# A change to a kernel

A Trainium2 kernel in raw Bass. Each change is traced through the code before it is run; then its result is given, and at the end why.

## The inputs

From the reference program:

~~~python
D_MODEL = 1024
BATCH = 1
SEQ = 256
DEPTH = 2
MEM_LEN = 256
ROPE_THETA = 500000.0
ROPE_FRAC = 4
LN_EPS = 1e-5
NEG_INF = -1e30
DEEPNORM_ALPHA = (2 * DEPTH) ** 0.25
DEEPNORM_BETA = (8 * DEPTH) ** -0.25
A_HEADS = 4
A_QK_DIM = D_MODEL // 32
A_V_DIM = 2 * A_QK_DIM
A_QBLK = 128
B_HEADS = 6
B_HEAD_DIM = D_MODEL // 16
B_GROUPS = ((128, 1), (512, 4), (2048, 16))
C_HEADS = 4
C_K_DIM = 3 * D_MODEL // 64
C_V_DIM = 3 * D_MODEL // 32
C_GATE_RANK = 16
C_GATE_TAU = 16.0
C_CHUNK = 16
IN_SPLITS = (
    A_HEADS * 2 * A_QK_DIM, A_HEADS * 2 * A_QK_DIM, A_HEADS * A_V_DIM,
    B_HEADS * B_HEAD_DIM, B_HEADS * B_HEAD_DIM, B_HEADS * B_HEAD_DIM,
    C_HEADS * C_K_DIM, C_HEADS * C_K_DIM, C_HEADS * C_V_DIM, C_HEADS * C_V_DIM,
    C_GATE_RANK,
)
IN_BOUNDS = tuple(int(c) for c in np.cumsum((0,) + IN_SPLITS))
IN_COLS = IN_BOUNDS[-1]
VALUE_SLOTS = (2, 5, 8)
XA_HEADS = 4
XA_HEAD_DIM = D_MODEL // XA_HEADS
N_EXPERTS = 8
TOP_K = 2
F_MOE = 7 * D_MODEL // 2
~~~

The reference program's inputs, by name, type and shape:

~~~text
x: float32 [1, 256, 1024]
mem: float32 [1, 256, 1024]
positions: int32 [1, 256]
w_in: float32 [2, 1024, 3088]
lam_q1: float32 [2, 32]
lam_k1: float32 [2, 32]
lam_q2: float32 [2, 32]
lam_k2: float32 [2, 32]
diff_norm_g: float32 [2, 64]
gla_wa2: float32 [2, 16, 192]
gla_ba: float32 [2, 192]
gla_norm_g: float32 [2, 96]
w_out: float32 [2, 1024, 1024]
ln_mix_g: float32 [2, 1024]
ln_mix_b: float32 [2, 1024]
xa_wq: float32 [2, 1024, 1024]
xa_wkv: float32 [2, 1024, 2048]
xa_wo: float32 [2, 1024, 1024]
ln_xa_g: float32 [2, 1024]
ln_xa_b: float32 [2, 1024]
ffd_w13: float32 [1, 1024, 5632]
ffd_w2: float32 [1, 2816, 1024]
moe_router: float32 [1, 1024, 8]
moe_w13: float32 [1, 8, 1024, 7168]
moe_w2: float32 [1, 8, 3584, 1024]
ln_ffn_g: float32 [2, 1024]
ln_ffn_b: float32 [2, 1024]
~~~

## The kernel

This version passes the check below. Parts that the changes do not touch are left out, as marked.

~~~python
import math
from contextlib import ExitStack
import numpy as np
import concourse.bass as bass
from concourse import mybir
F32 = mybir.dt.float32
I32 = mybir.dt.int32
F32R = mybir.dt.float32r
ALU = mybir.AluOpType
ACT = mybir.ActivationFunctionType
AX = mybir.AxisListType.X
P = 128
D = 1024
S = 256
T = S // P
KC = D // P
N = 512
# ... lines 18 to 31 left out
F_DENSE = 2816
NE, F_MOE = 8, 3584
EXTRA = 3
# ... lines 35 to 37 left out
SPLIT_SLOTS = 3
# ... lines 39 to 56 left out
def high_homes():
    homes = {}
    turn = 0
    for l, n, g in SPLIT_HALVES:
# ... lines 61 to 64 left out
        elif n >= MIX_PANELS:
# ... lines 66 to 81 left out
MOE_PAIRS = F_MOE // N
ITEM_HALVES = 6 * MOE_PAIRS
# ... lines 84 to 91 stand in the diff
GSTEPS = LEVELS + 2
MAGIC = 1.5 * 2.0 ** 23
PI2 = (6.28125, 0.0019350051879882812, 3.0198e-07)
def shape_constants():
# ... lines 96 to 104 left out
    level = np.zeros((P, LEVELS, P // 2), np.int32)
# ... lines 106 to 117 left out
    zeros = np.zeros((P, D), np.float32)
    return {"zeros": zeros, "mask_a": mask_a, "mask_b": mask_b, "level": level, "square": square,
            "rows": np.ascontiguousarray(rows)}
def bass_decoder(nc, a, out):
    ctx = ExitStack()
    with ctx:
        def sb(name, shape, dt=F32):
            return ctx.enter_context(nc.sbuf_tensor(name, shape, dt))
        def sem(name):
            return ctx.enter_context(nc.semaphore(name))
# ... lines 128 to 134 left out
        ident, before, ones, place = (square[:, n, :] for n in range(4))
# ... lines 136 to 151 left out
        oh = sb("oh", [P, 2, T, NE])
        row = sb("row", [P, T, NE])
# ... lines 154 to 159 stand in the diff
        gates = sb("gates", [P, T, 12])
        slot = sb("slot", [P, T, 12])
        cnt = sb("cnt", [P, 4, NE])
        wr = sb("wr", [P, EXTRA, NE])
        table = sb("table", [P, 5])
        table_i = sb("table_i", [P, 5], I32)
        with ExitStack() as scope:
            def sbe(name, shape, dt=F32):
                return scope.enter_context(nc.sbuf_tensor(name, shape, dt))
            w_hi = sbe("w_hi", [P, SPLIT_SLOTS, HALF], F32R)
            w_lo = sbe("w_lo", [P, SPLIT_SLOTS, HALF], F32R)
            he_hi = sbe("he_hi", [P, F_MOE // P, P], F32R)
            he_lo = sbe("he_lo", [P, F_MOE // P, P], F32R)
            xe_hi = sbe("xe_hi", [P, KC, P], F32R)
            xe_lo = sbe("xe_lo", [P, KC, P], F32R)
            accum = sbe("accum", [P, T, D])
            acc = accum[:, :, :]
            y_hi = sbe("y_hi", [P, D], F32R)
            y_lo = sbe("y_lo", [P, D], F32R)
            sge = sbe("sge", [P, 2, N])
# ... lines 180 to 186 stand in the diff
                return scope.enter_context(nc.sbuf_tensor(name, shape, F32R))
            late_r = twin("late_r", [P, 4 * KC * N])[:, :]
# ... lines 189 to 193 left out
        late = sb("late", [P, 4 * KC * N])[:, :]
# ... lines 195 to 204 left out
        xa_lo = [late_r[:, c0:c0 + D].rearrange("p (c s) -> p c s", c=KC) for c0 in (11264, 4096)]
# ... lines 206 to 256 left out
        ps = ctx.enter_context(nc.psum_tensor("ps", [P, 8, N], F32))
# ... lines 258 to 285 left out
        gate_silu = sem("gate_silu")
        scores_ready, score_taken = sem("scores_ready"), sem("score_taken")
# ... lines 288 to 295 stand in the diff
        gla_out, gla_square = sem("gla_out"), sem("gla_square")
        oa_squared = sem("oa_squared")
# ... lines 298 to 315 left out
        sel_ready, back_ready = sem("sel_ready"), sem("back_ready")
        g_taken, he_ready = sem("g_taken"), sem("he_ready")
        misc_ready = [sem(f"misc_ready{b}") for b in range(2)]
        misc_taken = [sem(f"misc_taken{b}") for b in range(2)]
        y_half, y_high, y_split = sem("y_half"), sem("y_high"), sem("y_split")
        scattered = [sem(f"scattered{b}") for b in range(2)]
        added = [sem(f"added{b}") for b in range(2)]
        acc_init = sem("acc_init")
# ... lines 324 to 381 left out
        def score_view(u, i):
            if u < 4:
                return ps[:, 4 + i, 0:P * (u % 2 + 1)]
            j, t = divmod(i, 2)
# ... lines 386 to 388 left out
        def wait_used(engine, index):
            l, n, g = DENSE_HALVES[index]
            if n == L1 - 1:
                engine.wait_ge(w2_ready, T)
            elif g == 0 or n >= L1 - W2_P:
                own = sum(1 for m, k, c in DENSE_HALVES[:index + 1] if (c == 0 or k >= L1 - W2_P) and k != L1 - 1)
                engine.wait_ge(dense_used, own)
            elif IN_P <= n < IN_P + KV_P:
# ... lines 397 to 400 left out
        def level_bank(s, hp):
            return (5 if s % 2 else 4) + 2 * hp
# ... lines 403 to 408 stand in the diff
            def load_x(t, signal):
                sp.dma_start(x[:, t, :], a["x"][0].rearrange("(t p) d -> p t d", p=P)[:, t, :]).then_inc(signal, 16)
            load_x(0, x_in)
            sp.dma_start(ident, a["square"][:, 0, :]).then_inc(x_in, 16)
            sp.dma_start(raw_half(*SPLIT_HALVES[0])[:, 0:2, :], dense_src(*SPLIT_HALVES[0])[:, 0:2, :])\
                .then_inc(first_in, 16)
            sp.dma_start(raw_half(*SPLIT_HALVES[0])[:, 2:4, :], dense_src(*SPLIT_HALVES[0])[:, 2:4, :])\
                .then_inc(dense_in[0], 16)
            load_x(1, x_rest)
            def load_constants():
# ... lines 419 to 430 left out
                ):
                    sp.dma_start(dst, src).then_inc(const_in, 16)
            def load_rank(l):
                sp.dma_start(w_rank[:, l, :, :], a["w_in"][l].rearrange("(c p) n -> p c n", p=P)[:, :, C_RANK:])\
                    .then_inc(rank_in, 16)
# ... lines 436 to 444 stand in the diff
                if k:
                    sp.wait_ge(ln_done, T * k)
                for n, w in enumerate((g, b)):
                    sp.dma_start(ln_gb[:, n, :], a[w][l:l + 1, :].to_broadcast([P, D])).then_inc(ln_in, 16)
            def dense(l, n):
                for g in range(1 if n == L1 - 1 else 2):
# ... lines 451 to 453 left out
                    if at >= DENSE_SLOTS:
                        wait_used(sp, at - DENSE_SLOTS)
                    sp.dma_start(raw_half(l, n, g), dense_src(l, n, g)).then_inc(dense_in[at % DENSE_SLOTS], 16)
# ... lines 457 to 459 left out
            for l in range(DEPTH):
                for n in range(L1 if l == 0 else MIX_PANELS):
                    dense(l, n)
                    if l == 0 and n == 1:
                        sp.dma_start(mem_tok, a["mem"][0].rearrange("(t p) d -> p t d", p=P)).then_inc(mem_in, 16)
# ... lines 465 to 472 left out
                    if l == 0 and n == MIX_PANELS - 1:
                        for m, w in enumerate(("ln_xa_g", "ln_xa_b")):
                            sp.dma_start(ln_cols[:, m, :], a[w][DEPTH - 1].rearrange("(c p) -> p c", p=P),
# ... lines 476 to 478 left out
            def item_half(q, i, e):
                if q < 4 * MOE_PAIRS:
                    c0 = (q // 2 % 2) * F_MOE + q // 4 * N
                    r = 4 * (q % 2)
                    src = a["moe_w13"][0, e].rearrange("(c p) n -> p c n", p=P)[:, r:r + 4, c0:c0 + N]
# ... lines 484 to 487 left out
                sp.dma_start(slot, src).then_inc(raw_in[q % RAW_SLOTS], 16)
            def item_halves(i, e, first=0):
                for q in range(first, ITEM_HALVES):
                    if first and q == first + 6:
                        load_ln(5)
# ... lines 493 to 502 stand in the diff
                    wait_used(sp, max(i for i in range(len(DENSE_HALVES)) if i % DENSE_SLOTS == slot))
                elif slot == DENSE_SLOTS:
                    wait_used(sp, max(HALF_AT[name] for name in SPLIT_HALVES if HIGH_HOME[name] == "ring"))
                else:
                    sp.wait_ge(gla_out, T * DEPTH)
                item_half(q, 0, 0)
            item_halves(0, 0, RAW_SLOTS)
            with sp.Fori(1, NE) as i:
                item_halves(i, i)
            sp.wait_ge(table_ready, 1)
            n_items = sp.value_load(table_i[0:1, 0:1], min_val=NE, max_val=NE + EXTRA)
            with sp.If(n_items > NE):
                with sp.Fori(NE, n_items) as i:
                    e = sp.value_load(table_i[0:1, bass.ds(i - (NE - 1), 1)], min_val=0, max_val=NE - 1)
                    item_halves(i, e)
            for m, (t, at) in enumerate(((0, slice(0, D)), (1, slice(0, N)), (1, slice(N, D)))):
                sp.wait_ge(ln_done, T * 5 + m + 1)
                sp.dma_start(out[0].rearrange("(t p) d -> p t d", p=P)[:, t, at], acc[:, t, at]).then_inc(out_done, 16)
            sp.wait_ge(out_done, 16 * 3)
        @block.gpsimd
        def _(pool):
# ... lines 524 to 528 left out
                pool.memset(qk[:, parity, 1, :], 0.0).then_inc(zeros_ready, 1)
            def power(k, c):
# ... lines 531 to 537 stand in the diff
                    for c in range(2):
# ... lines 539 to 545 stand in the diff
                power(POWERS * l, slice(0, 8))
                pool.wait_ge(pv_done, UNITS * (l + 1))
                clear(0)
                for t in range(T):
                    power(POWERS * l + 1 + t, slice(4 * t, 4 * t + 4))
# ... lines 551 to 556 stand in the diff
            step = [0]
            def done(ins):
                step[0] += 1
                ins.then_inc(sstep, 1)
                act.wait_ge(sstep, step[0])
            def take(l, n, t, dst, signal):
# ... lines 563 to 565 left out
                act.copy(dst, ps[:, b, :]).then_inc(signal, 1)
                act.wait_ge(signal, signal_count[signal.name] + 1)
                signal_count[signal.name] += 1
                act.sem_inc(acc_taken[b], 1)
            signal_count = {h_act.name: 0, q_act.name: 0}
            def turn(m, dst, tiles=range(T)):
                for t in tiles:
                    b = 2 * t
                    act.wait_ge(tp_ready[b], m + 1)
                    act.copy(dst[:, 0:4, t * P:(t + 1) * P],
# ... lines 576 to 583 left out
            def split_high(count):
                for _ in range(count):
# ... lines 586 to 591 left out
                    act.copy(high_half(*name), as_high(raw_half(*name), *name)).then_inc(dense_hi, 1)
                    dense_splits[0] += 1
            def take_piece(l, i):
                act.wait_ge(kv_psum, 2 * KV_P * l + i + 1)
                act.copy(piece_out(i), ps[:, piece_bank(i), :]).then_inc(kv_act, 1)
# ... lines 597 to 601 left out
            def first_high():
                act.wait_ge(first_in, 16)
                act.copy(high_half(*SPLIT_HALVES[0])[:, 0:2, :], raw_half(*SPLIT_HALVES[0])[:, 0:2, :]).then_inc(first_hi, 1)
            def rest_high():
                act.wait_ge(dense_in[0], 16)
                act.copy(high_half(*SPLIT_HALVES[0])[:, 2:4, :], raw_half(*SPLIT_HALVES[0])[:, 2:4, :]).then_inc(dense_hi, 1)
# ... lines 608 to 612 left out
            def high(q, i, first=False):
# ... lines 614 to 616 left out
                act.copy(w_hi[:, q % SPLIT_SLOTS, :], ring[:, RAW_ORDER[q % RAW_SLOTS], :]).then_inc(hi_ready, 1)
# ... lines 618 to 621 left out
            for l in range(DEPTH):
                for n in range(IN_P):
# ... lines 624 to 637 left out
                    if n == 1:
                        act.wait_ge(rank_in, 16 * (l + 1))
                        act.copy(wr_hi, w_rank[:, l, :, :]).then_inc(wr_high, 1)
                    if n == 2:
                        act.wait_ge(rankT_psum, l + 1)
                        act.copy(rankT, ps[0:CR, 4, 0:S]).then_inc(rankT_sb, 1)
# ... lines 644 to 650 left out
                    if n == 4:
                        split_high(1)
                        act.wait_ge(decT_psum, l + 1)
                        act.copy(tr[:, 14:16, :], ps[:, 6, :].rearrange("p (b s) -> p b s", b=2)).then_inc(decT_sb, 1)
# ... lines 655 to 680 left out
                for u in range(UNITS):
                    if u == 4:
                        act.wait_ge(pv_done, UNITS * l + 4)
                        act.copy(o_tok[:, :, 0:S], ps[:, 0, :].rearrange("p (t n) -> p t n", t=T)).then_inc(oa_taken, 1)
# ... lines 685 to 771 left out
                if l == 0:
                    for n in range(FFN_CHUNKS + 1):
                        if n < FFN_CHUNKS:
                            w = min(N, F_DENSE - n * N)
                            for t in range(T):
# ... lines 777 to 782 left out
                                act.sem_inc(acc_taken[t], 1)
# ... lines 784 to 786 left out
                        if n >= 1:
                            m = n - 1
                            c = min(4, F_DENSE // P - 4 * m)
                            for t in range(T):
                                act.wait_ge(hT_psum[t], m + 1)
                                act.copy(h_hi[:, 4 * m:4 * m + c, t * P:(t + 1) * P],
# ... lines 793 to 797 left out
                    turn_split(TURN["x3", l], (0,))
                    split_high(2)
# ... lines 800 to 827 stand in the diff
                        if n >= 2:
                            act.wait_ge(he_ready, MOE_PAIRS * i + n)
                        act.activation(sge[:, n % 2, :], ps[:, 2 * (n % 2), :], ACT.Silu).then_inc(g_taken, 1)
# ... lines 831 to 846 stand in the diff
            done(act.mul(mv[:, 1, 0:1], var[:, 4:5], 1.0 / D))
            done(act.mul(var[:, 5:6], var[:, 4:5], -1.0 / D))
            act.activation(spread, acc[:, 1, :], ACT.Square, bias=var[:, 5:6], accum_out=var[:, 1:2])\
                .then_inc(mean_ready, 1)
        @block.vector
        def _(dve):
            step = [0]
            def done(ins):
                step[0] += 1
                ins.then_inc(vstep, 1)
                dve.wait_ge(vstep, step[0])
            signal_count = {h_dve.name: 0, q_dve.name: 0}
            def take(l, n, t, dst, signal):
# ... lines 860 to 865 left out
                dve.sem_inc(acc_taken[b], 1)
# ... lines 867 to 872 left out
            def norm_of(columns, width):
                done(dve.tensor_scalar(var[:, columns], var[:, columns], 1.0 / width, EPS, ALU.mult, ALU.add))
                dve.sem_inc(var_ready, 1)
            def layer_norm(k, xx, t, of_squares=None, parts=1):
# ... lines 877 to 882 left out
                dve.sem_inc(var_ready, 1)
# ... lines 884 to 887 left out
                for m in range(parts):
                    at = slice(m * D // parts, (m + 1) * D // parts)
                    done(dve.scalar_tensor_tensor(xx[:, at], xx[:, at], rstd[:, t:t + 1], ln_gb[:, 1, at], ALU.mult, ALU.add))
                    dve.sem_inc(ln_done, 1)
            def residual(l, n0, n, t):
# ... lines 893 to 897 left out
                dve.sem_inc(acc_taken[b], 1)
                done(dve.bn_stats(stats[:, t, n, :], xs))
            x_turns, dense_splits = [0], [0]
            def turn_split(m, tiles=range(T), low_into=None, high=x_hi, low=x_lo):
                for t in tiles:
                    for g in range(2):
# ... lines 904 to 906 left out
                        into = low[at] if low_into is None else low_into[t][:, 4 * g:4 * g + 4, :]
# ... lines 908 to 917 left out
            def low(q, i):
                dve.wait_ge(hi_ready, ITEM_HALVES * i + (q + 1))
                dve.tensor_tensor(w_lo[:, q % SPLIT_SLOTS, :], ring[:, RAW_ORDER[q % RAW_SLOTS], :],
                                  w_hi[:, q % SPLIT_SLOTS, :].bitcast(F32), ALU.subtract).then_inc(lo_ready, 1)
# ... lines 922 to 942 left out
            rf = angr[:, :, :, :].rearrange("p a t f -> p a (t f)")
            done(dve.scalar_tensor_tensor(rf[:, 1, :], rf[:, 0, :], -1.0, rf[:, 0, :], ALU.mult, ALU.min))
            done(dve.tensor_scalar(angr[:, 1, :, :], angr[:, 1, :, :], math.pi / 2, None, ALU.add))
            dve.sem_inc(angles, 1)
# ... lines 947 to 960 left out
            def level_exponents(v):
                half = (P // 2) >> v
                sums_v = decay_sum[:, :, :, :].rearrange("p a t s -> p (a t s)").rearrange("p (n w) -> p n w", w=2 * half)
                into = dec[:, v, :].rearrange("p (n w) -> p n w", w=2 * half)
# ... lines 965 to 972 left out
            for l in range(DEPTH):
                lam_init = 0.8 - 0.6 * math.exp(-0.3 * l)
                for n in range(IN_P):
# ... lines 976 to 993 left out
                    if n == 1:
# ... lines 995 to 997 left out
                        dve.sem_inc(lam_dots, 1)
                        done(dve.tensor_scalar(g_a[:, l, :], g_a[:, l, :], 1.0 - lam_init, None, ALU.mult))
                    if n == 2:
# ... lines 1001 to 1004 left out
                        dve.sem_inc(rope_done, 1)
                    if n == 3:
# ... lines 1007 to 1011 left out
                        dve.sem_inc(z_abs, 1)
# ... lines 1013 to 1038 left out
                def masked_max(u):
# ... lines 1040 to 1052 left out
                    dve.sem_inc(score_taken, 1)
# ... lines 1054 to 1061 left out
                    dve.sem_inc(max_ready, 1)
# ... lines 1063 to 1078 left out
                for u in range(UNITS):
# ... lines 1080 to 1090 left out
                    if u == 4:
# ... lines 1092 to 1094 left out
                        dve.sem_inc(dec_diff, 1)
# ... lines 1096 to 1129 left out
                def combine(s):
# ... lines 1131 to 1135 left out
                    else:
# ... lines 1137 to 1139 left out
                        for hp in range(2):
                            into = st[:, hp].rearrange("p b (n w) -> p b n w", n=n)[:, :, :, half:]
# ... lines 1142 to 1144 left out
                    dve.sem_inc(level_taken, 1)
# ... lines 1146 to 1149 left out
                dve.sem_inc(dilated_taken, 1)
# ... lines 1151 to 1165 left out
                for t in range(T):
# ... lines 1167 to 1172 left out
                    dve.sem_inc(mixed, 1)
# ... lines 1174 to 1192 left out
                def cross_max(t):
# ... lines 1194 to 1197 left out
                    dve.sem_inc(xmax_ready, 1)
                def cross_output(t):
# ... lines 1200 to 1208 left out
                    dve.sem_inc(xo_taken, 1)
# ... lines 1210 to 1237 left out
                else:
                    pairs = [P, NE, NE]
                    def centre(t):
                        done(dve.bn_aggr(mv[:, t, :], stats[:, t, :, :]))
                        done(dve.tensor_scalar(var[:, t:t + 1], mv[:, t, 1:2], EPS, None, ALU.add))
                        dve.sem_inc(var_ready, 1)
# ... lines 1244 to 1253 left out
                    def choose(t):
# ... lines 1255 to 1268 left out
                        dve.sem_inc(chosen_ready, 1)
# ... lines 1270 to 1280 left out
                    dve.sem_inc(ln_done, 1)
# ... lines 1282 to 1292 left out
                    dve.sem_inc(ln_done, 1)
                if l == 0:
                    for n in range(FFN_CHUNKS + 1):
                        if n < FFN_CHUNKS:
# ... lines 1297 to 1299 left out
                            for t in range(T):
# ... lines 1301 to 1308 left out
                                dve.sem_inc(acc_taken[2 + t], 1)
# ... lines 1310 to 1330 left out
                    dve.sem_inc(router_scaled, 1)
                    for t in range(T):
                        dve.wait_ge(w2_ready, t + 1)
                        for n in range(2):
                            xs = x[:, t, n * N:(n + 1) * N]
                            done(dve.scalar_tensor_tensor(xs, xs, ALPHA, ps[:, t + 2 * n, :], ALU.mult, ALU.add))
# ... lines 1337 to 1344 left out
                    split_low(1)
            full = [P, T, NE]
# ... lines 1347 to 1353 stand in the diff
                dve.tensor_tensor(lo, ps[:, 6 + b, :].rearrange("p (c s) -> p c s", c=4), hi.bitcast(F32),
                                  ALU.subtract).then_inc(misc_taken[b], 1)
# ... lines 1356 to 1360 left out
            def gate_logits():
                for c in range(2):
                    done(dve.tensor_scalar(oh[:, c], order[:, :, :], float(c), None, ALU.is_equal))
                    done(dve.tensor_tensor(lg[:, 1], oh[:, c], lg[:, 0], ALU.mult))
                    done(dve.tensor_reduce(rmx[:, c, :], lg[:, 1], AX, ALU.add))
                done(dve.tensor_tensor(rmx[:, 2, :], rmx[:, 0, :], rmx[:, 1, :], ALU.subtract))
                dve.sem_inc(gate_diff, 1)
            def gate_weights():
                dve.wait_ge(gate_exp, 1)
                done(dve.tensor_scalar(rmx[:, 3, :], rmx[:, 2, :], 1.0, None, ALU.add))
                done(dve.reciprocal(rmx[:, 0, :], rmx[:, 3, :]))
                done(dve.tensor_tensor(rmx[:, 1, :], rmx[:, 0, :], rmx[:, 2, :], ALU.mult))
# ... lines 1373 to 1376 left out
            def extra_items(part):
                if part == 0:
                    dve.wait_ge(count_psum, 1)
                    done(dve.tensor_scalar(cnt[:, 0, :], ps[:, 4, 32:32 + NE], float(P), None, ALU.is_gt))
                    done(dve.tensor_tensor_scan(cnt[:, 1, :], ones[:, 0:NE], cnt[:, 0, :], 0.0, ALU.mult, ALU.add))
                    done(dve.tensor_scalar(table[:, 0:1], cnt[:, 1, NE - 1:NE], float(NE), None, ALU.add))
                    done(dve.tensor_tensor(cnt[:, 2, :], cnt[:, 1, :], cnt[:, 0, :], ALU.subtract))
                elif part <= EXTRA:
                    r = part - 1
                    done(dve.tensor_scalar(wr[:, r, :], cnt[:, 2, :], float(r), None, ALU.is_equal))
# ... lines 1387 to 1389 left out
                    done(dve.tensor_reduce(table[:, r + 1:r + 2], cnt[:, 3, :], AX, ALU.add))
                    done(dve.tensor_tensor(rtmp[:, :, :], gates[:, :, 0:NE], wb, ALU.mult))
                    done(dve.tensor_reduce(gates[:, :, NE + r:NE + r + 1].rearrange("p t o -> p (t o)"), rtmp[:, :, :], AX, ALU.add))
                    done(dve.tensor_scalar(rtmp[:, :, :], slot[:, :, 0:NE], float(P), None, ALU.subtract))
                    done(dve.tensor_tensor(rtmp[:, :, :], rtmp[:, :, :], wb, ALU.mult))
                    done(dve.tensor_reduce(slot[:, :, NE + r:NE + r + 1].rearrange("p t o -> p (t o)"), rtmp[:, :, :], AX, ALU.add))
# ... lines 1396 to 1401 stand in the diff
                done(dve.tensor_scalar(row_step[:, 0, :], row_step[:, 0, :], float(NE - 1), float(P), ALU.add, ALU.mult))
                done(dve.tensor_scalar(row_step[:, 1, :], eid, float(P), -1.0, ALU.mult, ALU.add))
                done(dve.scalar_tensor_tensor(row[:, :, :], slot[:, :, 0:NE], float(P),
                                              row_step[:, 0, :].unsqueeze(1).to_broadcast(full), ALU.is_gt, ALU.mult))
                done(dve.tensor_tensor(row[:, :, :], row[:, :, :], slot[:, :, 0:NE], ALU.add))
                done(dve.tensor_tensor(row[:, :, :], row[:, :, :], row_step[:, 1, :].unsqueeze(1).to_broadcast(full), ALU.add))
                for c in range(2):
                    done(dve.tensor_tensor(rtmp[:, :, :], oh[:, c], row[:, :, :], ALU.mult))
                    done(dve.tensor_reduce(row_of[:, c, :], rtmp[:, :, :], AX, ALU.add))
                dve.tensor_copy(row_i[:, :, :], row_of[:, :, :]).then_inc(rows_known, 1)
            def take_y(i, halves=range(2)):
                for n in halves:
# ... lines 1414 to 1427 stand in the diff
                        gate_logits()
                    if first and q == 5:
                        dve.tensor_scalar(acc, x[:, :, :], ALPHA, None, ALU.mult).then_inc(acc_init, 1)
                    if first and q == 6:
# ... lines 1432 to 1452 stand in the diff
                    if q in TURNED_AT:
# ... lines 1454 to 1473 stand in the diff
            layer_norm(5, acc, 0)
            dve.wait_ge(mean_ready, 1)
            layer_norm(5, acc, 1, 1.0 / D, parts=2)
        @block.tensor
        def _(pe):
# ... lines 1479 to 1525 left out
            def piece(l, i, chunks=range(KC)):
# ... lines 1527 to 1536 left out
                for step in chunks:
# ... lines 1538 to 1542 left out
                    for k in parts:
# ... lines 1544 to 1546 left out
                        for m, (p, q) in enumerate(HI_LO):
                            rows_of = (memT_hi, memT_lo)[p]
                            weights = low_half(l, IN_P + n, g)[:, c, :] if q else high_chunk(l, IN_P + n, g, c)
                            first, last = k == 0 and m == 0, k == KC - 1 and m == 2
# ... lines 1551 to 1570 left out
            for l in range(DEPTH):
# ... lines 1572 to 1865 left out
                if l == 0:
# ... lines 1867 to 1904 left out
                    last = F_DENSE // P // 2 - 1
# ... lines 1906 to 1928 left out
                else:
# ... lines 1930 to 1952 left out
                    def gather_tile(t, g):
# ... lines 1954 to 1963 left out
                        if t == T - 1:
                            ins.then_inc(misc_ready[g], 1)
# ... lines 1966 to 1990 left out
                        gather_tile(1, g)
            def misc_bank(j, i):
# ... lines 1993 to 2002 stand in the diff
                    ins = pe.transpose(ps[:, 6 + b, c * P:(c + 1) * P], xg[:, k * P:(k + 1) * P], ident)
                ins.then_inc(misc_ready[b], 1)
            def turn_item(n, i, j):
                pe.wait_ge(he_ready, MOE_PAIRS * i + (n + 2))
                b = misc_bank(j, i)
                for c in range(4):
                    ins = pe.transpose(ps[:, 6 + b, c * P:(c + 1) * P], hge[:, n % 2, c * P:(c + 1) * P], ident)
                ins.then_inc(misc_ready[b], 1)
            pe.matmul(ps[:, 4, 32:32 + NE], ones, chosen[:, 0, :], start=True, stop=False)
            pe.matmul(ps[:, 4, 32:32 + NE], ones, chosen[:, 1, :], start=False, stop=True).then_inc(count_psum, 1)
            pe.sem_inc(half_used, SPLIT_SLOTS)
            def products(i, q, bank, x_hi, x_lo, chunks, cols, awaited=True):
                hi, lo = half_view(w_hi, q, SPLIT_SLOTS), half_view(w_lo, q, SPLIT_SLOTS)
                for m, (xs, w) in enumerate(((x_hi, hi), (x_lo, hi), (x_hi, lo))):
# ... lines 2017 to 2019 left out
                        pe.wait_ge(lo_ready, ITEM_HALVES * i + (q + 1))
                    for c, (k, first, last) in enumerate(chunks):
# ... lines 2022 to 2041 stand in the diff
                        pe.wait_ge(misc_taken[q], 1)
                    taken = (g_taken, he_ready)[g]
                    if r == 0 and n >= 2:
                        pe.wait_ge(taken, MOE_PAIRS * i + n)
                    elif r == 0 and n == 0:
# ... lines 2047 to 2054 stand in the diff
                    chunks = [(k, k == 0, k == 4 * MOE_PAIRS - 1)
                              for k in range(2 * (q - 4 * MOE_PAIRS), 2 * (q - 4 * MOE_PAIRS) + 2)]
                    return products(i, q, 4 + g, he_hi, he_lo, chunks, slice(g * N, (g + 1) * N), g == 0)
                for q in range(4 * MOE_PAIRS, ITEM_HALVES):
                    jj, r = divmod(q - 4 * MOE_PAIRS, 2)
# ... lines 2060 to 2069 stand in the diff
                    elif q == ITEM_HALVES - 2:
                        second(q, 0)
                        second(q + 1, 0).then_inc(y_half, 1)
                    else:
                        second(q - 1, 1).then_inc(half_used, 1)
# ... lines 2075 to 2100 stand in the diff
def kernel(**inputs):
    import concourse.bacc as bacc
# ... lines 2103 to 2111 left out
    result = nc.dram_tensor("out_0_dram", (1, S, D), F32, kind="ExternalOutput").ap()
# ... lines 2113 to 2115 left out
~~~

## The check

Each version is built for the chip and then run in the instruction-level simulator with its race detector on. The run must end, and the outputs must be finite and agree with the reference within bounds. A version can fail by a data race, a semaphore race, a deadlock, NaN or inf, wrong values, a read of memory that it has not written, or a refusal by the build. The simulator fills memory that was never written with NaN and refuses most reads of bytes that still belong to an earlier tile.

## Change 1, to the kernel above

~~~diff
--- before.py
+++ after.py
@@ -84,8 +84,8 @@
 UNITS = 7
 TURNED_AT = [4 * n + 11 for n in range(MOE_PAIRS - 1)] + [35]
 GATHERED_AT = [37, 40]
-SCATTERED_AT = [4, 5, 10, 11]
-ADDED_AT = [7, 8, 13, 14]
+COMBINED_AT = [20, 24, 28, 32]
+MISC_USES = (5, 4)
 EXTRAS_AT = [8, 11, 15, 19, 23]
 SENT_AT = [13, 17, 21, 25]
 LEVELS = 7
@@ -154,6 +154,9 @@
         row_of = sb("row_of", [P, 2, T])
         row_i = sb("row_i", [P, 2, T], I32)
         row_step = sb("row_step", [P, 2, NE])
+        kept = sb("kept", [P, 2, T])
+        kept_w = sb("kept_w", [P, 2, T])
+        kept_i = sb("kept_i", [P, 2, T], I32)
         rtmp = sb("rtmp", [P, T, NE])
         rmx = sb("rmx", [P, 4, T])
         chosen = sb("chosen", [P, T, NE])
@@ -180,7 +183,6 @@
             hge = sbe("hge", [P, 2, N])
             sel = sbe("sel", [P, T, P])
             back = sbe("back", [P, T, P])
-            xg = sbe("xg", [P, D])
             backT = sbe("backT", [P, T * P], F32R)
         with ExitStack() as scope:
             def twin(name, shape):
@@ -288,8 +290,9 @@
         max_ready, probs_ready, diff_ready = sem("max_ready"), sem("probs_ready"), sem("diff_ready")
         turn_ready, turn_taken, pv_done = sem("turn_ready"), sem("turn_taken"), sem("pv_done")
         oa_taken, dilated_taken = sem("oa_taken"), sem("dilated_taken")
-        rows_cleared, rows_known, rows_out, rows_in = (
-            sem(name) for name in ("rows_cleared", "rows_known", "rows_out", "rows_in"))
+        rows_known, rows_moved, rows_in = sem("rows_known"), sem("rows_moved"), sem("rows_in")
+        CLEARED = 16 * (NE + EXTRA + 1)
+        rows_stored, fetch_ready = sem("rows_stored"), sem("fetch_ready")
         dec_diff, dec_exp = sem("dec_diff"), sem("dec_exp")
         level_ready, level_scores, level_taken = sem("level_ready"), sem("level_scores"), sem("level_taken")
         zeros_ready, cross_taken = sem("zeros_ready"), sem("cross_taken")
@@ -403,6 +406,7 @@
         def cross_bank(t, i):
             return ps[:, 4 + 2 * t + i // 2, i % 2 * S:(i % 2 + 1) * S]
         sent = nc.dram_tensor("sent_rows", (NE + EXTRA + 1, P, D), F32).ap()
+        xg, y_out = x[:, 0, :], x[:, 1, :]
         block = ctx.enter_context(nc.Block())
         @block.sync
         def _(sp):
@@ -436,9 +440,9 @@
             def clear_rows(part):
                 each = (NE + EXTRA + 1) // KV_P
                 for n in range(each * part, each * (part + 1)):
-                    sp.dma_start(sent[n], a["zeros"]).then_inc(rows_cleared, 16)
+                    sp.dma_start(sent[n], a["zeros"]).then_inc(rows_in, 16)
             def load_rows(i):
-                sp.dma_start(xg[:, :], sent[i]).then_inc(rows_in, 16)
+                sp.dma_start(xg, sent[i]).then_inc(rows_in, 16)
             def load_ln(k):
                 l, s = divmod(k, 3)
                 g, b = (("ln_mix_g", "ln_mix_b"), ("ln_xa_g", "ln_xa_b"), ("ln_ffn_g", "ln_ffn_b"))[s]
@@ -493,10 +497,14 @@
                     sp.wait_ge(lo_ready, ITEM_HALVES * i + (q - RAW_SLOTS + 1))
                     item_half(q, i, e)
                     if first and q == 34:
-                        sp.wait_ge(rows_out, 16 * 2 * T)
+                        sp.wait_ge(rows_moved, 16 * 2 * T)
+                        sp.wait_ge(acc_init, 1)
                         load_rows(1)
-                    if not first and q == 12:
-                        sp.wait_ge(misc_ready[0], 5 * i + 1)
+                    if not first and q == 14:
+                        sp.wait_ge(y_high, 2 * i)
+                        sp.dma_start(sent[i], y_out).then_inc(rows_stored, 16)
+                    if not first and q == 30:
+                        sp.wait_ge(rows_stored, 16 * i)
                         load_rows(i + 1)
             for q, slot in enumerate(RAW_ORDER):
                 if slot < DENSE_SLOTS:
@@ -531,7 +539,7 @@
                 pool.wait_ge(var_ready, k + 1)
                 pool.tensor_tensor(rstd[:, c], var[:, c], mhalf[:, c], ALU.pow).then_inc(rstd_ready, 1)
             def send_rows():
-                pool.wait_ge(rows_cleared, 16 * (NE + EXTRA + 1))
+                pool.wait_ge(rows_in, CLEARED)
                 pool.wait_ge(ln_done, T * (3 * DEPTH - 1))
                 pool.wait_ge(rows_known, 1)
                 for t in range(T):
@@ -539,7 +547,15 @@
                         pool.wait_ge(lo_ready, SENT_AT[2 * t + c])
                         pool.indirect_dma_start(sent.rearrange("e p d -> (e p) d"),
                                                 bass.IndirectOffsetOnAxis(row_i[:, c, t:t + 1], 0), x[:, t, :], None)\
-                            .then_inc(rows_out, 16)
+                            .then_inc(rows_moved, 16)
+            def fetch_rows():
+                pool.wait_ge(fetch_ready, 1)
+                for n in range(2 * T):
+                    t, c = divmod(n, 2)
+                    if n >= 2:
+                        pool.wait_ge(rows_known, n)
+                    pool.indirect_dma_start((xg, y_out)[c], None, sent.rearrange("e p d -> (e p) d"),
+                                            bass.IndirectOffsetOnAxis(kept_i[:, c, t:t + 1], 0)).then_inc(rows_moved, 16)
             for l in range(DEPTH):
                 pool.wait_ge(scores_ready, UNITS * l + 1)
                 clear(1)
@@ -551,6 +567,7 @@
                 for n in range(3 * T):
                     if l == DEPTH - 1 and n == 2 * T:
                         send_rows()
+                        fetch_rows()
                     power(POWERS * l + 3 + n, slice(n % T, n % T + 1))
         @block.scalar
         def _(act):
@@ -800,28 +817,34 @@
             def misc(j, i, dst, groups, signal):
                 q = 2 + j
                 b, uses = q % 2, q // 2
-                act.wait_ge(misc_ready[b], (uses + 1) if j < 0 else 5 * i + (uses + 1))
+                act.wait_ge(misc_ready[b], (uses + 1) if j < 0 else MISC_USES[b] * i + (uses + 1))
                 act.copy(dst, ps[:, 6 + b, 0:groups * P].rearrange("p (c s) -> p c s", c=groups)).then_inc(signal, 1)
             def gather_high(i, j, g):
                 misc(j + g, i, xe_hi[:, 4 * g:4 * g + 4, :], 4, xe_split)
             for g in range(2):
                 gather_high(0, -2, g)
             act.sem_inc(g_taken, 1)
-            def take_y(i):
+            def take_y(i, into):
                 for n in range(2):
                     if n == 0:
                         act.wait_ge(y_half, i + 1)
                     else:
                         act.wait_ge(half_used, ITEM_HALVES * i + (ITEM_HALVES + SPLIT_SLOTS))
-                    act.copy(y_hi[:, n * N:(n + 1) * N], ps[:, 4 + n, :]).then_inc(y_high, 1)
-            def item(i, first=False):
+                    act.copy(into[:, n * N:(n + 1) * N], ps[:, 4 + n, :]).then_inc(y_high, 1)
+            def item(i, first=False, final=False):
                 for q in range(SPLIT_SLOTS if first else 0, ITEM_HALVES):
+                    if final and q == 15:
+                        act.wait_ge(rows_stored, 16 * i)
+                    if final and q == 16:
+                        act.wait_ge(rows_in, 16 * i + (CLEARED + 16))
+                    if final and q == 17:
+                        act.sem_inc(fetch_ready, 1)
                     high(q, i)
                     if first and q == 5:
                         act.wait_ge(gate_diff, 1)
                         act.activation(rmx[:, 2, :], rmx[:, 2, :], ACT.Exp).then_inc(gate_exp, 1)
                     if q == SPLIT_SLOTS - 1:
-                        take_y(i - 1)
+                        take_y(i - 1, y_out)
                     if q % 4 == 0 and 4 <= q <= 4 * MOE_PAIRS:
                         n = q // 4 - 1
                         act.wait_ge(half_used, ITEM_HALVES * i + (4 * n + 2 + SPLIT_SLOTS))
@@ -831,16 +854,19 @@
                     if q in TURNED_AT:
                         n = TURNED_AT.index(q)
                         misc(n, i, he_hi[:, 4 * n:4 * n + 4, :], 4, he_split)
-                    if q in GATHERED_AT:
+                    if q in GATHERED_AT and not final:
                         gather_high(i, 7, GATHERED_AT.index(q))
-                misc(9, i, backT[:, :].rearrange("p (c s) -> p c s", c=2), 2, misc_taken[1])
+                if final:
+                    misc(7, i, backT[:, :].rearrange("p (c s) -> p c s", c=2), 2, misc_taken[1])
             item(0, first=True)
             act.wait_ge(table_ready, 1)
-            n_items = act.value_load(table_i[0:1, 0:1], min_val=NE, max_val=NE + EXTRA)
             last = act.value_load(table_i[0:1, 4:5], min_val=NE - 1, max_val=NE + EXTRA - 1)
-            with act.Fori(1, n_items) as i:
+            act.wait_ge(rows_moved, 16 * 2 * T)
+            act.wait_ge(acc_init, 1)
+            with act.Fori(1, last) as i:
                 item(i)
-            take_y(last)
+            item(last, final=True)
+            take_y(last, y_hi)
             act.wait_ge(last_added, 1)
             spread = sge[:, :, :].rearrange("p b n -> p (b n)")
             done(act.activation(spread, acc[:, 1, :], ACT.Copy, accum_out=var[:, 4:5]))
@@ -1347,7 +1373,6 @@
             def over(v):
                 return v.unsqueeze(2).to_broadcast(full)
             dve.sem_inc(he_ready, 1)
-            dve.sem_inc(y_split, 2)
             def misc_low(j, i, hi, lo, split, count):
                 b = j % 2
                 dve.wait_ge(split, count)
@@ -1396,6 +1421,7 @@
                 else:
                     done(dve.tensor_scalar(table[:, 4:5], table[:, 0:1], -1.0, None, ALU.add))
                     done(dve.tensor_copy(table_i[:, :], table[:, :]))
+                    kept_rows()
                     dve.sem_inc(table_ready, 1)
             def row_places():
                 done(dve.tensor_tensor(row_step[:, 0, :], cnt[:, 2, :], eid, ALU.subtract))
@@ -1414,14 +1440,27 @@
                     dve.wait_ge(y_high, 2 * i + (n + 1))
                     dve.tensor_tensor(y_lo[:, n * N:(n + 1) * N], ps[:, 4 + n, :], y_hi[:, n * N:(n + 1) * N].bitcast(F32),
                                       ALU.subtract).then_inc(y_split, 1)
-            def add_up(i, part, last_banks=False):
+            def add_up(i, part):
                 t, n = divmod(part, 2)
-                bank = n if last_banks and t == 1 else 4 + n
-                dve.wait_ge(scattered[n], 2 * i + (t + 1))
+                bank = n if t == 1 else 4 + n
+                dve.wait_ge(scattered[n], t + 1)
                 xs = acc[:, t, n * N:(n + 1) * N]
                 dve.scalar_tensor_tensor(xs, ps[:, bank, :], gates[:, t, bass.ds(i, 1)], xs, ALU.mult, ALU.add)\
                     .then_inc(added[n], 1)
-            def item(i, first=False):
+            def kept_rows():
+                done(dve.tensor_scalar(row_step[:, 0, 0:1], table[:, 4:5], float(P), None, ALU.mult))
+                kf, rf = (v.rearrange("p c t -> p (c t)") for v in (kept[:, :, :], row_of[:, :, :]))
+                done(dve.tensor_scalar(kf, rf, row_step[:, 0, 0:1], None, ALU.is_lt))
+                done(dve.tensor_tensor(kept_w[:, :, :], kept[:, :, :], rmx[:, 0:2, :], ALU.mult))
+                done(dve.scalar_tensor_tensor(kept[:, :, :], row_of[:, :, :], float(P), kept[:, :, :], ALU.add, ALU.mult))
+                done(dve.tensor_copy(kept_i[:, :, :], kept[:, :, :]))
+            def combine_rows(n):
+                t, c = divmod(n, 2)
+                if c == 0:
+                    dve.wait_ge(rows_moved, 16 * (2 * T + n + 2))
+                dve.scalar_tensor_tensor(acc[:, t, :], (xg, y_out)[c], kept_w[:, c, t:t + 1], acc[:, t, :],
+                                         ALU.mult, ALU.add).then_inc(rows_known, 1)
+            def item(i, first=False, final=False):
                 for q in range(SPLIT_SLOTS if first else 0, ITEM_HALVES):
                     low(q, i)
                     if first and q == 3:
@@ -1432,21 +1471,19 @@
                         gate_weights()
                     if first and q in EXTRAS_AT:
                         extra_items(EXTRAS_AT.index(q))
-                    if not first and q == SPLIT_SLOTS - 1:
-                        take_y(i - 1)
-                    if not first and q in ADDED_AT:
-                        add_up(i - 1, ADDED_AT.index(q))
+                    if final and q in COMBINED_AT:
+                        combine_rows(COMBINED_AT.index(q))
                     if q % 4 == 2 and 6 <= q <= 4 * MOE_PAIRS + 2:
                         n = (q - 6) // 4
                         dve.wait_ge(g_taken, MOE_PAIRS * i + (n + 2))
                         dve.wait_ge(half_used, ITEM_HALVES * i + (4 * n + 4 + SPLIT_SLOTS))
                         if n >= 2:
-                            dve.wait_ge(misc_ready[n % 2], 5 * i + (n // 2 + 1))
+                            dve.wait_ge(misc_ready[n % 2], MISC_USES[n % 2] * i + (n // 2 + 1))
                         dve.tensor_tensor(hge[:, n % 2, :], sge[:, n % 2, :], ps[:, 2 * (n % 2) + 1, :], ALU.mult)\
                             .then_inc(he_ready, 1)
                     if first and q == 9:
                         row_places()
-                    if q == 20:
+                    if final and q == 18:
                         for t in range(T):
                             ins = dve.tensor_scalar(back[:, t, :], place, slot[:, t, bass.ds(i, 1)], None, ALU.is_equal)
                         ins.then_inc(back_ready, 1)
@@ -1454,20 +1491,20 @@
                         n = TURNED_AT.index(q)
                         misc_low(n, i, he_hi[:, 4 * n:4 * n + 4, :], he_lo[:, 4 * n:4 * n + 4, :], he_split,
                                  MOE_PAIRS * i + (n + 1))
-                    if q in GATHERED_AT:
+                    if q in GATHERED_AT and not final:
                         g = GATHERED_AT.index(q)
                         gather_low(i, 7, g, 2 * i + (g + 3))
             item(0, first=True)
-            n_items = dve.value_load(table_i[0:1, 0:1], min_val=NE, max_val=NE + EXTRA)
             last = dve.value_load(table_i[0:1, 4:5], min_val=NE - 1, max_val=NE + EXTRA - 1)
-            with dve.Fori(1, n_items) as i:
+            with dve.Fori(1, last) as i:
                 item(i)
+            item(last, final=True)
             take_y(last)
             for t in range(T):
                 for n in range(2):
-                    add_up(last, 2 * t + n, last_banks=True)
+                    add_up(last, 2 * t + n)
             for n in range(2):
-                dve.wait_ge(added[n], 2 * last + 2)
+                dve.wait_ge(added[n], 2)
             dve.sem_inc(last_added, 1)
             for n in range(2):
                 done(dve.bn_stats(stats[:, 0, n, :], acc[:, 0, n * N:(n + 1) * N]))
@@ -1993,10 +2030,10 @@
                 q = 2 + j
                 b, uses = q % 2, q // 2
                 if j >= 0:
-                    pe.wait_ge(misc_taken[b], 5 * i + uses)
+                    pe.wait_ge(misc_taken[b], MISC_USES[b] * i + uses)
                 return b
             def turn_rows(i, j, g):
-                pe.wait_ge(rows_in, 16 * i + 16)
+                pe.wait_ge(rows_in, 16 * i + (CLEARED + 16))
                 b = misc_bank(j, i)
                 for c in range(4):
                     k = 4 * g + c
@@ -2022,20 +2059,18 @@
                         ins = pe.matmul(ps[:, bank, :], xs[:, k, :], w[:, c, cols], start=(first and m == 0),
                                         stop=(last and m == 2))
                 return ins
-            def scatter(i, part, last_banks=False):
+            def scatter(i, part):
                 t, n = divmod(part, 2)
-                bank = n if last_banks and t == 1 else 4 + n
+                bank = n if t == 1 else 4 + n
                 if part == 0:
-                    pe.wait_ge(misc_taken[1], 5 * i + 6)
+                    pe.wait_ge(misc_taken[1], MISC_USES[1] * i + 5)
                 if t == 0:
-                    pe.wait_ge(y_split, 2 * i + (n + 3))
-                elif not last_banks:
-                    pe.wait_ge(added[n], 2 * i + 1)
+                    pe.wait_ge(y_split, n + 1)
                 onto = backT[:, t * P:(t + 1) * P]
                 pe.matmul(ps[:, bank, :], onto, y_hi[:, n * N:(n + 1) * N], start=True, stop=False)
                 pe.matmul(ps[:, bank, :], onto, y_lo[:, n * N:(n + 1) * N], start=False, stop=True)\
                     .then_inc(scattered[n], 1)
-            def item(i, first=False):
+            def item(i, first=False, final=False):
                 for q in range(4 * MOE_PAIRS):
                     n, g, r = q // 4, q // 2 % 2, q % 2
                     if first and q < 2:
@@ -2047,8 +2082,6 @@
                         pe.wait_ge(taken, MOE_PAIRS * i + 1)
                     chunks = [(k, k == 0, k == KC - 1) for k in range(4 * r, 4 * r + 4)]
                     products(i, q, 2 * (n % 2) + g, xe_hi, xe_lo, chunks, slice(0, N)).then_inc(half_used, 1)
-                    if q in SCATTERED_AT and not first:
-                        scatter(i - 1, SCATTERED_AT.index(q))
                     if q % 4 == 3 and n >= 1:
                         turn_item(n - 1, i, n - 1)
                 def second(q, g):
@@ -2060,10 +2093,9 @@
                     if q == 4 * MOE_PAIRS and first:
                         pe.wait_ge(table_ready, 1)
                     if q == 4 * MOE_PAIRS and not first:
-                        for n in range(2):
-                            pe.wait_ge(added[n], 2 * i)
+                        pe.wait_ge(y_high, 2 * i)
                     if r == 0:
-                        pe.wait_ge(misc_taken[jj % 2], 5 * i + (jj // 2 + 2))
+                        pe.wait_ge(misc_taken[jj % 2], MISC_USES[jj % 2] * i + (jj // 2 + 2))
                     if q < ITEM_HALVES - 2:
                         second(q, 0)
                         second(q, 1).then_inc(half_used, 1)
@@ -2075,26 +2107,27 @@
                         second(q, 1).then_inc(half_used, 1)
                     if q == 31:
                         turn_item(6, i, 6)
-                    if q == 33:
+                    if q == 33 and not final:
                         turn_rows(i, 7, 0)
-                    if q == 37:
+                    if q == 37 and not final:
                         turn_rows(i, 8, 1)
-                    if q == 39:
-                        pe.wait_ge(back_ready, i + 1)
-                        b = misc_bank(9, i)
+                    if q == 39 and final:
+                        pe.wait_ge(back_ready, 1)
+                        b = misc_bank(7, i)
                         for t in range(T):
                             ins = pe.transpose(ps[:, 6 + b, t * P:(t + 1) * P], back[:, t, :], ident)
                         ins.then_inc(misc_ready[b], 1)
-                for b in range(2):
-                    pe.wait_ge(misc_taken[b], 5 * i + (6 - b))
+                if not final:
+                    for b in range(2):
+                        pe.wait_ge(misc_taken[b], MISC_USES[b] * i + (6 - b))
             item(0, first=True)
-            n_items = pe.value_load(table_i[0:1, 0:1], min_val=NE, max_val=NE + EXTRA)
             last = pe.value_load(table_i[0:1, 4:5], min_val=NE - 1, max_val=NE + EXTRA - 1)
-            with pe.Fori(1, n_items) as i:
+            with pe.Fori(1, last) as i:
                 item(i)
+            item(last, final=True)
             for n in range(2):
                 for t in range(T):
-                    scatter(last, 2 * t + n, last_banks=True)
+                    scatter(last, 2 * t + n)
 _INS = ["x", "mem", "positions", "w_in", "lam_q1", "lam_k1", "lam_q2", "lam_k2", "diff_norm_g", "gla_wa2", "gla_ba",
         "gla_norm_g", "w_out", "ln_mix_g", "ln_mix_b", "xa_wq", "xa_wkv", "xa_wo", "ln_xa_g", "ln_xa_b",
         "ffd_w13", "ffd_w2", "moe_router", "moe_w13", "moe_w2", "ln_ffn_g", "ln_ffn_b"]
~~~

### Trace

1. Hunks in diff order.
- Constants: `SCATTERED_AT` and `ADDED_AT` go; `COMBINED_AT = [20, 24, 28, 32]` and `MISC_USES = (5, 4)` come.
- New SBUF `kept`, `kept_w`, `kept_i` (16 bytes a partition each); the 4 KiB `xg` tensor goes; `xg, y_out = x[:, 0, :], x[:, 1, :]`.
- Semaphores: `rows_cleared` merges into `rows_in`, `rows_out` into `rows_moved`; `rows_stored` and `fetch_ready` are new; `CLEARED = 16 * 12 = 192`.
- sync: new waits before `load_rows(1)`; a store of `y_out` to `sent[i]` at q 14; `load_rows(i + 1)` moves from q 12 to q 30.
- gpsimd: `fetch_rows` gathers by `kept_i`.
- scalar: `take_y` gets a target; a final item is peeled, with waits at q 15, 16 and 17.
- vector: per-item `add_up` becomes `kept_rows` plus `combine_rows`; the final item is peeled.
- tensor: scatter only after the last item; `back` transposes only in the final item; counts use `MISC_USES`.

2. Are the bank counts right? `misc_bank` uses `q = 2 + j`, `b = q % 2`. A non-final item runs j = 0..8. Bank 6 gets j = 0, 2, 4, 6, 8, five uses; bank 7 gets 1, 3, 5, 7, four. That is `(5, 4)`. In the final item the back transpose is `misc_bank(7, i)`, the fourth use of bank 7, waiting `misc_taken[1] >= 4i + 4`. Scatter waits `4i + 5`, which counts the two prologue gathers' one use of that bank plus four. The counts agree.

3. Are the row addresses right? Rows of y for item i-1 are stored in `sent[i]`, and `kept` becomes `(row_of + P) * (row_of < last * P)`. A row of item e goes to tile e+1, at most tile `last` = 10 of 12. A row that is not kept reads row 0 with weight 0, from a cleared or sent tile, so finite. `rmx[:, 0:2, :]` holds the gate weights from q 6, and `kept_rows` runs at q 23, after `row_places` at q 9 has finished with `row_step`. Values hold.

4. Is `x` free when it becomes `xg` and `y_out`? The load waits `rows_moved >= 64` (four sends of 16) and `acc_init`, and scalar waits both before `Fori(1, last)`. Those close the indirect DMAs' reads and the vector read of `x`. The item-0 gather on tensor precedes its products, and the `SENT_AT` waits on `lo_ready` need products.

5. Can the store to `sent[i]` hit an unfinished `load_rows(i)`? Tensor waits `rows_in >= 16 * (i - 1) + 208` in item i-1 before `y_half`; scalar's `y_high` follows that; the store waits `y_high >= 2i`. Ordered by that chain. The reuse of `y_out` in item i+1 follows `rows_stored >= 16 * i`, then `load_rows(i + 1)`, then tensor's `rows_in` wait, then `y_half`.

6. Does the final item progress? Put L for `last`. Scalar's final item has, before `high(q, i)`: `if final and q == 16: act.wait_ge(rows_in, 16 * i + (CLEARED + 16))`, hence 16L + 208. Increments of `rows_in`: 192 from clearing, then one load for each of tiles 1..L gives 192 + 16L. The missing 16 must come from `load_rows(L + 1)`, issued by sync in item L at q 30.

7. What does sync need to reach that? At each q of the item it first does `sp.wait_ge(lo_ready, ITEM_HALVES * i + (q - RAW_SLOTS + 1))`. At q 30, with R = `RAW_SLOTS` and `ITEM_HALVES = 42`, that is 42L + 31 - R.

8. What can `lo_ready` be while scalar sits at q 16? Highs 0..15 have been issued. `low(q, i)` waits `hi_ready >= 42L + q + 1`, so low 16 cannot start and `lo_ready` stays at 42L + 16. Sync gets past only if 31 - R <= 16, that is R >= 15.

9. How large is R? Its line is left out, but space bounds it. A half is four 512-column fp32 chunks per partition (`[:, r:r + 4, c0:c0 + N]`), 8 KiB, and `low` subtracts `w_hi` from a slot, so a ring slot holds 8 KiB. The ring lives beside the buffers of the item scope: `w_hi` and `w_lo` 24 KiB each, `he_hi` and `he_lo` 14 each, `xe_hi` and `xe_lo` 4 each, `accum` 8, `y_hi` and `y_lo` 4 each, `sge` 4, `hge` 4, `sel`, `back`, `backT` 1 each. The sum is 48 + 28 + 8 + 8 + 8 + 8 + 3 = 111 KiB. The Trainium skill's page on SBUF gives 224 KiB active per partition, about 208 usable. Fifteen slots are 120 KiB, and 111 + 120 = 231 KiB exceeds even 224. So R is at most 14, and with 208 KiB at most 12.

10. Could those slots overlay the item buffers? The ring is being filled and read while every one of these is in use within the item, so an overlay would lose data in the passing kernel. R below 15 therefore stands.

11. Trial with R = 10: sync waits for 42L + 21 before it may load half 30 and issue `load_rows(L + 1)`. `lo_ready` stops at 42L + 16. Scalar waits for that load's `rows_in`. Vector waits at low 16 for `hi_ready`; tensor waits for lo 16. Nobody else increments `rows_in`. A cycle: sync on vector, vector on scalar, scalar on sync. With R = 14 it still needs 42L + 17.

12. The q 15 wait, by contrast, is reachable: the store at q 14 needs `lo_ready >= 42L + 15 - R`, no more than 15.

13. Remaining places. `combine_rows(0)` waits `rows_moved >= 96`; the third fetch needs `rows_known >= 2`, so only the first two fetches can meet 96. `combine_rows(2)` waits 128, all four. The two combines of one token tile are separated by the slot-reuse chain through `lo_ready` and `half_used`. These lines run only after the stall, so they do not decide.

14. Weighing: counts, addresses and buffer reuse trace correctly up to the final item. The certain fault, on any schedule and any routing, is scalar's q 16 wait on a load that sync places behind half 30 of the same item. The forecast is a hang in the final item.

Verdict before the run: it deadlocks (chance of passing: 6 in 100).

### Result

The version deadlocked.

~~~text
DeadlockException: Deadlock detected!
simulate(): machine quiescent with 30 timeline(s) still parked — deadlock:
  core 0 I-10919: parked on SemWait { wait: SyncWait { sync_type: semaphore, id: 224, ant_name: Some("hi_ready"), wait_mode: sem_ge_reg, wait_value: None, wait_reg: Some("PE_tmp_10916") }, receive_overhead_ns: 29 }
  core 0 I-11449: parked on SemWait { wait: SyncWait { sync_type: semaphore, id: 225, ant_name: Some("lo_ready"), wait_mode: sem_ge_reg, wait_value: None, wait_reg: Some("SP_tmp_580") }, receive_overhead_ns: 0 }
  core 0 I-1208: parked on SemWait { wait: SyncWait { sync_type: semaphore, id: 181, ant_name: Some("fetch_ready"), wait_mode: sem_ge_imm, wait_value: Some(1), wait_reg: None }, receive_overhead_ns: 8 }
  core 0 I-2635: parked on SemWait { wait: SyncWait { sync_type: semaphore, id: 179, ant_name: Some("rows_in"), wait_mode: sem_ge_reg, wait_value: None, wait_reg: Some("Activation_tmp_2632") }, receive_overhead_ns: 4
~~~

## Trying a fix

Steps 6 to 8 found it. `Activation_tmp_2632` on `rows_in` is scalar's q 16 wait; `SP_tmp_580` on `lo_ready` is sync short of half 30; `fetch_ready` still lacks 1; `PE_tmp_10916` starves for `hi_ready`. Four of 30 parked timelines are shown. The repair must issue that load earlier.

~~~diff
--- before.py
+++ after.py
@@ -504,5 +504,5 @@
                         sp.wait_ge(y_high, 2 * i)
                         sp.dma_start(sent[i], y_out).then_inc(rows_stored, 16)
-                    if not first and q == 30:
+                    if not first and q == 16:
                         sp.wait_ge(rows_stored, 16 * i)
                         load_rows(i + 1)
~~~

At q 16 sync needs `lo_ready` at 42L + 17 - R, within the available 42L + 16 for any R of at least 1. The store at q 14 already waits `y_high >= 2 * i`, which follows the previous reads of `xg`, so the earlier load overwrites nothing live; `rows_stored` still precedes it. No count or space changes. The remaining risk is a fault in the fetch or combine that the stall hid; their counts, 96 and 128, agree. Chance of passing: 77 in 100.

The patched version passed the check.

The run confirms that the cycle is gone and that the fetch and combine now finish in the simulator; the patched version was not run on a chip. The patch cures the fault. Sync now waits for the store two halves after issuing it, not sixteen. The try's count of 42L + 16 rests partly on left-out lines of `high` and `products`; the run shows that enough was reached. "The repair must issue that load earlier" is too strong: scalar's waits could move later instead, with `COMBINED_AT`.

## Why change 1 failed

A wait may not stand where the progress it withholds is progress that the awaited increment needs. The code's own waits give the rule here, so a chip would hang too (not run); the Trainium skill's hang-debugging page names unsatisfiable semaphore waits as a usual cause.

Before the change, sync issued the load at `q == 12`, and the tensor engine awaited it at q 33 of the same item; scalar had no wait on it.

The trace in hindsight. The forecast was right, and steps 6 to 8 decided it. Step 11 is false in "tensor waits for lo 16": the message parks a wait on `hi_ready` with a PE register. The cycle is unaffected. Step 1 lists a wait at q 17, but the line there is `act.sem_inc(fetch_ready, 1)`; the waits that the change adds to the loop of scalar's final item are at q 15 and q 16.

Steps 9 and 10 bounded the unprinted `RAW_SLOTS` at 14 by a space sum, resting on a slot size read from `item_half`, since `HALF` is not printed. The parked waits agree with that bound. Step 13's ordering of the two combines rests on left-out wait lines. The deadlock left it untested; the patched version leaves the combines as they were and passed with the race detector on.

To carry over. When a wait is added on a load that another queue issues behind waits of its own, or such a load is moved later, compare the progress the issuing queue needs with the progress reached where the waiting engine stops.
